# A change to a kernel

A Trainium2 kernel in raw Bass. Each change is traced through the code before it is run; then its result is given, and at the end why.

## The inputs

From the reference program:

~~~python
D_MODEL = 1024
BATCH = 1
SEQ = 512
DEPTH = 1
DEC_BATCH = 8
DEC_SEQ = 8
PAST_LEN = 4096
PAGE_SIZE = 128
N_HEADS = 8
HEAD_DIM = 64
D_ATTN = N_HEADS * HEAD_DIM
D_CONV = 512
CONV_W = 31
N_IDX_HEADS = 8
IDX_DIM = 32
TOPK_MAX = 256
D_FF = 2816
ROPE_THETA = 10000.0
EPS = 1e-6
Q_BLOCK = 128
IDX_W_SCALE = (N_IDX_HEADS * IDX_DIM) ** -0.5
SPLIT_SIZES = [D_CONV, D_CONV, D_ATTN, D_ATTN, D_ATTN, N_IDX_HEADS * IDX_DIM, IDX_DIM, N_IDX_HEADS, D_MODEL, D_MODEL]
P_IN = sum(SPLIT_SIZES)
SPLIT_AT = [int(i) for i in np.cumsum(SPLIT_SIZES)[:-1]]
kernel_name = "macaron_conv_dsa_hybrid_step"
_drawn_inputs = setup_inputs
def setup_inputs(seed: int = 0) -> dict:
    key = jax.random.key(seed)
    ks = jax.random.split(key, 32)
    n_pages = PAST_LEN // PAGE_SIZE
    n_phys = (DEC_BATCH * n_pages * 5) // 4
    def nrm(k, shape, scale):
        return jax.random.normal(k, shape, jnp.float32) * scale
    def gain(k, shape):
        return 1.0 + 0.05 * jax.random.normal(k, shape, jnp.float32)
    perm = jax.random.permutation(ks[6], n_phys)[:DEC_BATCH * n_pages]
    return {
        "x_prompt": nrm(ks[0], (BATCH, SEQ, D_MODEL), 1.0),
        "x_sample": nrm(ks[1], (DEC_BATCH, DEC_SEQ, D_MODEL), 1.0),
        "cache_k": nrm(ks[2], (DEPTH, n_phys, PAGE_SIZE, N_HEADS, HEAD_DIM), 1.0),
        "cache_v": nrm(ks[3], (DEPTH, n_phys, PAGE_SIZE, N_HEADS, HEAD_DIM), 1.0),
        "cache_idx_k": nrm(ks[4], (DEPTH, n_phys, PAGE_SIZE, IDX_DIM), 1.0),
        "state_conv": nrm(ks[5], (DEPTH, DEC_BATCH, CONV_W - 1, D_CONV), 0.5),
        "page_table": perm.reshape(DEC_BATCH, n_pages).astype(jnp.int32),
        "g_ffn1": gain(ks[7], (DEPTH, D_MODEL)),
        "w_ffn1_in": nrm(ks[8], (DEPTH, D_MODEL, 2 * D_FF), D_MODEL ** -0.5),
        "w_ffn1_out": nrm(ks[9], (DEPTH, D_FF, D_MODEL), D_FF ** -0.5),
        "g_mix": gain(ks[10], (DEPTH, D_MODEL)),
        "w_in": nrm(ks[11], (DEPTH, D_MODEL, P_IN), D_MODEL ** -0.5),
        "g_q": gain(ks[12], (DEPTH, HEAD_DIM)),
        "g_k": gain(ks[13], (DEPTH, HEAD_DIM)),
        "w_dw": nrm(ks[14], (DEPTH, CONV_W, D_CONV), CONV_W ** -0.5),
        "b_dw": nrm(ks[15], (DEPTH, D_CONV), 0.02),
        "g_cln": gain(ks[16], (DEPTH, D_CONV)),
        "b_cln": nrm(ks[17], (DEPTH, D_CONV), 0.02),
        "w_cout": nrm(ks[18], (DEPTH, D_CONV, D_MODEL), D_CONV ** -0.5),
        "w_aout": nrm(ks[19], (DEPTH, D_ATTN, D_MODEL), D_ATTN ** -0.5),
        "w_o": nrm(ks[20], (DEPTH, D_MODEL, D_MODEL), D_MODEL ** -0.5),
        "g_ffn2": gain(ks[21], (DEPTH, D_MODEL)),
        "w_ffn2_in": nrm(ks[22], (DEPTH, D_MODEL, 2 * D_FF), D_MODEL ** -0.5),
        "w_ffn2_out": nrm(ks[23], (DEPTH, D_FF, D_MODEL), D_FF ** -0.5),
    }
def setup_inputs(seed=0):
    import zlib
    import numpy as np
    out = dict(_drawn_inputs(seed))
    spreads = {}
    factors = {'g_q': 8.0, 'b_dw': 4.428, 'g_cln': 3.105, 'b_cln': 8.0, 'g_ffn2': 2.868}
    for name, (base, spread) in spreads.items():
        noise = np.random.default_rng([zlib.crc32(name.encode()), seed]).standard_normal(out[name].shape)
        drawn = base * np.exp(spread * noise) if base else spread * noise
        out[name] = __import__('jax').numpy.asarray(drawn.astype(out[name].dtype))
    for name, factor in factors.items():
        out[name] = (out[name] * factor).astype(out[name].dtype)
    return out
~~~

## The kernel

This version passes the check below. Parts that the changes do not touch are left out, as marked.

~~~python
from contextlib import ExitStack
import numpy as np
import concourse.bass as bass
from concourse import mybir
ALU = mybir.AluOpType
ACT = mybir.ActivationFunctionType
AX = mybir.AxisListType
F32 = mybir.dt.float32
F32R = mybir.dt.float32r
BF16 = mybir.dt.bfloat16
I32 = mybir.dt.int32
P = 128
D = 1024
SEQ, NSEQ, NEW = 512, 8, 8
NS = NSEQ * NEW
NT = NS + SEQ
HALF = NT // 2
KD = D // P
# ... lines 19 to 33 left out
RING = 6
# ... lines 35 to 48 left out
def constants():
# ... lines 50 to 57 left out
        half = d // 2
# ... lines 59 to 61 left out
    half, seq, qry = p % 32 // 16, 2 * (p // 32) + p % 16 // 8, p % 8
# ... lines 63 to 67 left out
    col = np.arange(32)
# ... lines 69 to 85 left out
def hybrid_step(nc, inp, con, out):
    ctx = ExitStack()
    with ctx:
        base0 = 16512
        used = {}
        def place(off, items):
            res = []
            for name, shape, dt in items:
                size = int(np.prod(shape[1:])) * (2 if dt == BF16 else 4)
                size = (size + 31) // 32 * 32
                assert off + size <= 229344, (name, off, size)
                res.append(nc.alloc_sbuf_tensor_at(name, list(shape), dt, offset=off))
                used[name] = (off, size)
                off += size
            return res, off
        (xT, h_hi, h_lo, w_raw, w_hi, w_lo, rstd, ident, ones, g1c, gmc, g2c, causal, ptile), arena = place(base0, [
            ("xT", (P, KD, NT), F32), ("h_hi", (P, KD, NT), F32R), ("h_lo", (P, KD, NT), F32R),
            ("w_raw", (P, 2, 1024), F32), ("w_hi", (P, 2, 1024), F32R), ("w_lo", (P, 2, 1024), F32R),
            ("rstd", (P, NT), F32), ("ident", (P, P), F32), ("ones", (P, P), F32),
            ("g1c", (P, KD), F32), ("gmc", (P, KD), F32), ("g2c", (P, KD), F32), ("causal", (P, P), F32),
            ("ptile", (P, 2), I32)])
# ... lines 107 to 113 left out
        (a_lo,), _ = place(used["aF"][0], [("a_lo", (P, KF, NT), F32R)])
        (lo2,), e_ = place(used["aF"][0] + (KF - 2) * NT * 4, [("lo2", (P, 1024), F32R)])
        assert e_ <= used["hrB"][0]
        (silu_g, ut2, wq, bh, bl), _ = place(used["g2c"][0] + used["g2c"][1], [
            ("silu_g", (P, 2, NT), F32), ("ut2", (P, 2, HALF), F32), ("wq", (P, 14, 1024), F32),
            ("bh", (P, 7, 4, HALF), F32R), ("bl", (P, 7, 4, HALF), F32R)])
        (blf,), _ = place(used["bl"][0], [("blf", (P, 7, 4, HALF), F32)])
        (wqr,), _ = place(used["wq"][0], [("wqr", (P, 14, 1024), F32R)])
        (silu_0,), e_ = place(used["bh"][0] + 6 * 4 * HALF * 4, [("silu_0", (P, 2, NT), F32)])
        assert e_ <= used["bl"][0]
        (a_hi,), _ = place(used["bh"][0], [("a_hi", (P, KF, NT), F32R)])
        (sq,), _ = place(arena, [("sq", (P, KD, NT), F32)])
# ... lines 126 to 132 left out
        (ring,), _ = place(used["vnp"][0], [("ring", (P, RING, 1024), F32)])
        (a1h, silu1, prod1), e_ = place(used["vnp"][0], [("a1h", (P, 8, SEQ), F32R), ("silu1", (P, 2, SEQ), F32), ("prod1", (P, 2, SEQ), F32)])
        assert e_ <= used["qTs"][0]
        (a1l,), _ = place(m1, [("a1l", (P, 8, SEQ), F32R)])
        (xs, hTs, tmps), e_ = place(used["S"][0], [("xs", (NS, D), F32), ("hTs", (P, KD, NS), F32), ("tmps", (NS, 512), F32)])
        assert e_ <= used["attT"][0]
        (xnp,), _ = place(used["h_hi"][0], [("xnp", (P, 4, D), F32)])
        (sqp,), _ = place(used["h_lo"][0], [("sqp", (P, KD, SEQ), F32)])
        (hfp,), _ = place(used["w_hi"][0], [("hfp", (P, 3, SEQ), F32)])
        (xg,), e_ = place(used["h_hi"][0], [("xg", (P, KD, SEQ), F32)])
        assert e_ <= used["h_lo"][0]
        (idxs, iros, qks, rt1s, rt2s), _ = place(m1, [
            ("idxs", (NS, 1, NI), F32), ("iros", (NS, 1, 12, ID), F32), ("qks", (NS, 2, DA), F32),
            ("rt1s", (NS, 2, H, 32), F32), ("rt2s", (NS, 2, H, 32), F32)])
        (U_p, yacc), _ = place(m1, [("U_p", (P, KC, CW - 1 + SEQ), F32), ("yacc", (P, KC, NT), F32)])
        (rp,), e_ = place(used["yacc"][0], [("rp", (P, 4, SEQ), F32)])
        (idxn,), _ = place(used["yacc"][0], [("idxn", (P, 4, NI), F32)])
        m2 = m1 + 4 * 2 * NT * 4
# ... lines 151 to 156 stand in the diff
        (c_hi, c_lo), _ = place(used["h_hi"][0], [("c_hi", (P, KC, NT), F32R), ("c_lo", (P, KC, NT), F32R)])
        (ikn,), _ = place(m1, [("ikn", (P, PAGE * ID), F32)])
        (qn,), _ = place(used["kTp"][0], [("qn", (P, 4, DA), F32)])
        (rt1, rt2), _ = place(used["qTp"][0], [("rt1", (P, 4, H, 32), F32), ("rt2", (P, 4, H, 32), F32)])
        (qk_sq,), _ = place(used["qTp"][0], [("qk_sq", (P, 4, DA), F32)])
        (qrep,), _ = place(used["S"][0], [("qrep", (NS, IH, 4, ID), F32)])
        (ikT, qbd, wst, relud), _ = place(m2, [
            ("ikT", (P, 2, 32, P), F32), ("qbd", (P, NSEQ, 2, P), F32), ("wst", (P, NSEQ, 2, 2, 32), F32), ("relud", (P, 4, 512), F32)])
        (relud2,), _ = place(used["kTp"][0], [("relud2", (P, 4, 512), F32)])
        (a_s, aTs), _ = place(used["qbd"][0], [("a_s", (NS, FF), F32), ("aTs", (P, KF, NS), F32)])
        (hns,), _ = place(used["a_s"][0], [("hns", (NS, D), F32)])
        (EQ, CUM, SEL), _ = place(m2, [("EQ", (P, WIDTH), F32), ("CUM", (P, WIDTH), F32), ("SEL", (P, WIDTH), F32)])
# ... lines 169 to 171 left out
        (RTi,), _ = place(used["S"][0], [("RTi", (P, 16, P), I32)])
        (adig, bdig, ohA, ohB), _ = place(m2, [
            ("adig", (P, 16, P), BF16), ("bdig", (P, 16, P), BF16), ("ohA", (P, 2, NPAGE, 16, 8), BF16), ("ohB", (P, 2, NPAGE, 16, 8), BF16)])
        (tmpi,), _ = place(used["ohA"][0], [("tmpi", (P, 16, P), I32)])
        (X, lblo, pgp), _ = place(used["ohB"][0] + used["ohB"][1], [("X", (P, NSEQ, P), F32), ("lblo", (P, 8, P), F32), ("pgp", (P, 64, 16), F32)])
        (bd,), _ = place(m2, [("bd", (P, P, 16), F32)])
        (dptb,), _ = place(used["ohA"][0] + used["tmpi"][1], [("dptb", (P, P, 16), F32)])
# ... lines 179 to 182 left out
        (kv, G, qb, kprod, sgb, U_s, nlog), _ = place(m2, [
            ("kv", (P, KV, 2, DA), F32), ("G", (P, 16, NS), F32), ("qb", (P, 4, DA), F32), ("kprod", (P, 2, DA), F32),
            ("sgb", (P, 2, NT), F32), ("U_s", (P, KC, NSEQ, CW - 1 + NEW), F32), ("nlog", (NS, H, NS), F32)])
# ... lines 186 to 191 left out
        (conv_mean, ysq), _ = place(used["sgb"][0], [("conv_mean", (P, NT), F32), ("ysq", (P, KC, NT), F32)])
# ... lines 193 to 204 left out
        (t_hi, t_lo), _ = place(used["vns"][0], [("t_hi", (P, KA, NT), F32R), ("t_lo", (P, KA, NT), F32R)])
        (m_hi, m_lo), _ = place(m2, [("m_hi", (P, KD, NT), F32R), ("m_lo", (P, KD, NT), F32R)])
# ... lines 207 to 209 left out
        (ropet, ropei), _ = place(lookups, [("ropet", (P, TB, HD), F32), ("ropei", (P, TB, ID), F32)])
# ... lines 211 to 216 stand in the diff
            if name not in sems:
                sems[name] = ctx.enter_context(nc.semaphore(name))
            return sems[name]
        block = ctx.enter_context(nc.Block())
        U_FFN = KD // 4 * 2 * (FF // 256) + 4 * 6
        U1, UA = 0, U_FFN
        NATIVE, N_RING = 40, 82
        SLOT = (4, 1, 3, 5, 0, 2)
        NB, NG = 16, 24
        WIDE = N_RING
        RING_AT = [i % 10 for i in range(WIDE)] + [i % RING for i in range(N_RING - WIDE)]
        def ring_slot(i):
            s = RING_AT[i]
            return ring[:, s, :] if s < RING else (w_raw, spare)[(s - RING) // 2][:, (s - RING) % 2, :]
        def ring_count(i):
# ... lines 232 to 238 stand in the diff
        UP = U2 + 4
# ... lines 240 to 265 left out
        STEP_0 = 11
# ... lines 267 to 272 stand in the diff
        def in_unit(i):
# ... lines 274 to 289 left out
        def keys_at(first, last):
            return [n for n in range(NS) if first <= KEYS[n] < last]
# ... lines 292 to 305 left out
        win_v = inp["w_in"].rearrange("o (k p) n -> p (o k) n", p=P)
        @block.sync
        def _(sp):
# ... lines 309 to 316 left out
            def load(u, src, slot, n):
                sp.wait_ge(S_("lo_ready"), u + 1)
                sp.sem_inc(S_("turns"), 1)
                dst = w_raw[:, slot, 0:n]
                sp.dma_start(dst.rearrange("p (k n) -> p k n", k=src.shape[1]), src).then_inc(S_(f"raw{slot}"), 16)
# ... lines 322 to 375 left out
            def query_load(n):
                if n >= 4:
                    sp.wait_ge(S_("kv_used"), n - 3)
                sp.dma_start(qb[:, n % 4, :], q_dram[n:n + 1, :].to_broadcast([P, DA])).then_inc(S_(f"qb{n % 4}"), 16)
            sent = [0]
# ... lines 381 to 400 left out
            def native_load(m, src, n):
                if m >= 6:
                    sp.wait_ge(S_("ring_used"), N_RING + m - 5)
                elif m in (1, 4):
                    sp.wait_ge(S_("lo_ready"), UA + (2 if m == 1 else 1))
                else:
                    sp.wait_ge(S_("unit_used"), UA + (1 if m in (0, 5) else 2))
                sp.dma_start(wn[:, SLOT[m % 6], 0:n].rearrange("p (k n) -> p k n", k=src.shape[1]), src).then_inc(S_(f"ring{m % RING}"), 16)
                queries(UA + m)
# ... lines 410 to 422 stand in the diff
                if n == 10:
                    sp.wait_ge(S_("qk_ready"), 3)
                    for b in range(4):
                        for key, src in (("k_", kn[:, b, :]), ("v_", vnp[:, b, :]), ("ik_", iro[:, b, 8, :])):
# ... lines 427 to 443 stand in the diff
            for i in range(4):
                for j in range(2):
                    load(UO + 2 * i + j, vo[:, 4 * j:4 * j + 4, i * 256:i * 256 + 256], j, 1024)
# ... lines 447 to 465 left out
        def _(pe):
# ... lines 467 to 471 left out
            def unit(u, slot, x_hi, x_lo, kc0, nk, half, first, last, between=None):
                pe.wait_ge(S_("lo_ready"), u + 3)
                hi = w_hi[:, slot, 0:nk * 256].rearrange("p (k n) -> p k n", k=nk)
                lo = w_lo[:, slot, 0:nk * 256].rearrange("p (k n) -> p k n", k=nk)
                for m in range(2):
                    if m and between:
                        between()
                    for k in range(nk):
                        for w, x, fst in ((hi, x_hi, True), (hi, x_lo, False), (lo, x_hi, False)):
                            for hf_ in range(2):
                                mm = pe.matmul(ps[:, 4 * half + 2 * m + hf_, 0:HALF], w[:, k, m * P:(m + 1) * P],
                                               x[:, kc0 + k, hf_ * HALF:(hf_ + 1) * HALF],
                                               start=(first and k == 0 and fst), stop=(last and k == nk - 1 and w is lo))
                mm.then_inc(S_("unit_used"), 1)
# ... lines 486 to 501 left out
            def stream_mm(bank, nk, n, x, k0, first, last):
                i = n_ring[0]
                pe.wait_ge(S_(f"ring{RING_AT[i]}"), ring_count(i))
                wt = ring_slot(i)[:, 0:nk * n].rearrange("p (k n) -> p k n", k=nk)
# ... lines 506 to 510 left out
            def prompt_unit(u, x_hi, x_lo, c0, kc0, nk, half, first, last):
                pe.wait_ge(S_("lo_ready"), u + 3)
                hi = w_hi[:, u % 2, 0:nk * 256].rearrange("p (k n) -> p k n", k=nk)
                lo = w_lo[:, u % 2, 0:nk * 256].rearrange("p (k n) -> p k n", k=nk)
                for m in range(2):
                    for k in range(nk):
                        for w, x, fst in ((hi, x_hi, True), (hi, x_lo, False), (lo, x_hi, False)):
                            mm = pe.matmul(ps[:, 2 * half + m, :], w[:, k, m * P:(m + 1) * P], x[:, kc0 + k, c0:c0 + SEQ],
                                           start=(first and k == 0 and fst), stop=(last and k == nk - 1 and w is lo))
                mm.then_inc(S_("unit_used"), 1)
            def rows_unit(u, slot, kc0):
                pe.wait_ge(S_("lo_ready"), u + 3)
# ... lines 523 to 529 stand in the diff
                                mm = pe.matmul(ps[:, 4 + 2 * m + hf_, 0:HALF], w[:, k, m * P:(m + 1) * P],
                                               x[:, kc0 + k, hf_ * HALF:(hf_ + 1) * HALF],
                                               start=(kc0 + k == 0 and fst), stop=(kc0 + k == KD - 1 and w is lo))
                mm.then_inc(S_("unit_used"), 1)
            def seventh(i, j):
                x = 4 if i % 2 else 2
# ... lines 536 to 542 stand in the diff
                    elif i == 2:
                        pe.wait_ge(S_("pong_free"), C_FFN + 1)
# ... lines 545 to 557 left out
                hi = left_hi(i, j).rearrange("p (k n) -> p k n", k=4)
                lo = (lo2[:, :] if (i, j) == (2, 0) else wqr[:, left(i, j), :]).rearrange("p (k n) -> p k n", k=4)
# ... lines 560 to 565 left out
            def last_unit(o):
                pe.wait_ge(S_("lo_ready"), UOUT + o + 3)
                kc0 = 4 * (o % 6)
                nk = min(4, KF - kc0)
                half = 1 - o // 6 % 2
                hi = wqr[:, 4 + o % 2, 0:nk * 256].rearrange("p (k n) -> p k n", k=nk)
                lo = wqr[:, 6 + o % 2, 0:nk * 256].rearrange("p (k n) -> p k n", k=nk)
# ... lines 573 to 652 left out
            for t in range(6):
                if t >= 2:
                    pe.wait_ge(S_("au_taken"), t - 1)
                for w in range(2):
                    for j in range(4 if t < 5 else 2):
                        if t < 5:
                            stream_mm(2 * (t % 2) + w, 2, 512, hTs, 2 * j, j == 0, j == 3)
# ... lines 660 to 666 stand in the diff
                        for j in range(4):
                            c = 4 * (f % 2) + j
                            mm = pe.transpose(ps[:, 6 + f % 2, j * P:(j + 1) * P], xnp[:, f // 2, c * P:(c + 1) * P], ident[:, :])
# ... lines 670 to 858 left out
            for g, n in enumerate((NI, DA, DA, DA)):
                for j in range(4):
# ... lines 861 to 867 left out
                    wt = wn[:, SLOT[(4 * g + j) % 6], 0:2 * n].rearrange("p (k n) -> p k n", k=2)
# ... lines 869 to 879 left out
                    mm.then_inc(S_("ring_used"), 1)
                    if g == 0 and j == 2:
                        mix_sums()
                    if g == 2:
                        if j == 0:
                            turn_index()
                        else:
# ... lines 887 to 894 stand in the diff
# ... lines 895 to 899 left out
# ... lines 900 to 916 stand in the diff
# ... lines 917 to 977 left out
            for n in range(N_MIX):
                def between():
                    if n in V_WITHIN:
                        values(V_WITHIN[n])
                    if n in (12, 13):
                        qk_turn(2 if n == 12 else 6)
# ... lines 984 to 990 stand in the diff
# ... lines 991 to 998 left out
# ... lines 999 to 1015 stand in the diff
# ... lines 1016 to 1087 left out
        def _(act):
# ... lines 1089 to 1196 left out
            def hi(u):
                split_hi(u, u % 2, n=usize(u), k=u // 2)
# ... lines 1199 to 1215 left out
            def prompt_norm(n, h_f):
                act.wait_ge(S_("ms_ready"), ROOT[f"prompt {n + 1}"])
                act.activation(rstd[:, NS:NT], rstd[:, NS:NT], ACT.Sqrt).then_inc(S_("root_ready"), 1)
                for k in range(KD):
                    act.wait_ge(S_("hf_ready"), KD * n + k + 1)
                    act.activation(h_hi[:, k, NS:NT], h_f(k), ACT.Copy).then_inc(S_("hhi_ready"), 1)
# ... lines 1222 to 1228 stand in the diff
                               ACT.Copy).then_inc(S_("xt_evac"), 1)
            act.wait_ge(S_("xt_evac"), 8)
            for k in range(KD):
                act.activation(sqp[:, k, :], xT[:, k, NS:NT], ACT.Square).then_inc(S_("sq_ready"), 1)
# ... lines 1233 to 1325 left out
            for g, (dst, n) in enumerate(((idxn, NI), (qn, DA), (kn, DA), (vnp, DA))):
                if g == 2:
                    evac_i()
                    act.wait_ge(S_("nat_evac"), 8)
# ... lines 1330 to 1339 stand in the diff
                        act.wait_ge(S_("ring_used"), N_RING + 4 * g + 4)
                    act.activation(dst[:, b, :], ps[:, (4 * g + b) % 8, 0:n], ACT.Copy, scale=rcol[:, b:b + 1]).then_inc(S_("nat_evac"), 1)
            def sigmoid(half):
                for m in range(2):
                    act.activation(halves(sgb[:, m, :]), pair_ps(half, m), ACT.Sigmoid).then_inc(S_("sgb_ready" if m == 0 else "mix_free"), 1)
            def fill(b):
# ... lines 1346 to 1348 left out
                act.activation((zq, zq2)[b % 2][:, :, :, 24:32], pT[:, :, :, t:t + 13:4].rearrange("p c h a -> p a c h"), ACT.Copy)\
                    .then_inc(S_("zq_ready"), 1)
# ... lines 1351 to 1367 stand in the diff
            act.wait_ge(S_("probsT_evac"), 2)
# ... lines 1369 to 1373 left out
# ... lines 1374 to 1379 stand in the diff
# ... lines 1380 to 1393 left out
            def state_out():
                act.wait_ge(S_("us_state"), 3 + 2 * KC)
                act.dma_start(out["conv_prompt"], unat[P - (CW - 1):P, 0, :]).then_inc(S_("unat_out"), 16)
                act.dma_start(out["conv_sample"][0, :, CW - 1 - NEW:CW - 1, :], unat[0:NS, 1, :]).then_inc(S_("unat_out"), 16)
            def qk_evac(f):
                act.wait_ge(S_("qkT_done"), f + 2)
# ... lines 1400 to 1418 stand in the diff
# ... lines 1419 to 1422 left out
            def gate_low(i):
                act.wait_ge(S_("gate_part"), i - 2)
# ... lines 1425 to 1431 stand in the diff
# ... lines 1432 to 1454 left out
            for i in range(35):
# ... lines 1456 to 1469 left out
                if i - 1 in HALF_AT[3:-1:4]:
# ... lines 1471 to 1484 stand in the diff
# ... lines 1485 to 1523 left out
        def _(dve):
# ... lines 1525 to 1534 left out
            def split_lo(u, slot, n=1024):
                dve.wait_ge(S_("hi_ready"), u + 1)
                dve.tensor_tensor(w_lo[:, slot, 0:n], w_raw[:, slot, 0:n], w_hi[:, slot, 0:n].bitcast(F32), ALU.subtract)\
                    .then_inc(S_("lo_ready"), 1)
            def add_squares(s, base, k0):
# ... lines 1540 to 1546 left out
# ... lines 1547 to 1553 stand in the diff
# ... lines 1554 to 1556 left out
                if (i, j) == (2, 0):
                    dve.wait_ge(S_("unit_used"), U2 + 3 + 3)
                    dve.tensor_tensor(lo2[:, :], wq[:, s, :], left_hi(i, j).bitcast(F32), ALU.subtract).then_inc(S_("lo_ready"), 1)
                    return
# ... lines 1561 to 1567 stand in the diff
                dve.wait_ge(S_("hi_ready"), UOUT + o + 1)
                if o < 2:
                    dve.wait_ge(S_("unit_used"), product(NP, 2 + o) + 3)
                dve.tensor_tensor(wqr[:, 6 + o % 2, 0:n], wq[:, 8 + o % 2, 0:n], wqr[:, 4 + o % 2, 0:n].bitcast(F32), ALU.subtract).then_inc(S_("lo_ready"), 1)
# ... lines 1572 to 1582 left out
                    dve.tensor_tensor(blf[:, j, :, :], blf[:, j, :, :], by_token(hf_), ALU.mult).then_inc(S_("hf_ready"), 1)
                def difference(j, a, b, n):
                    dve.wait_ge(S_("hf_ready"), 2 * KD + n)
                    dve.tensor_tensor(blf[:, j, :, :], blf[:, a, :, :], blf[:, b, :, :], ALU.subtract).then_inc(S_("hf_ready"), 1)
# ... lines 1587 to 1600 left out
                dve.sem_inc(S_("ping_free"), 1)
# ... lines 1602 to 1622 left out
                    dve.sem_inc(S_("pong_free"), 1)
# ... lines 1624 to 1670 left out
            dve.sem_inc(S_("lo_ready"), 2)
            dve.sem_inc(S_("unit_used"), 2)
# ... lines 1673 to 1711 left out
                    dve.tensor_tensor(h_lo[:, k, NS:NT], h_f[:, k % 3, :], h_hi[:, k, NS:NT].bitcast(F32), ALU.subtract).then_inc(S_("h_ready"), 1)
# ... lines 1713 to 1829 left out
                dve.sem_inc(S_("pong_free"), 1)
# ... lines 1831 to 1847 left out
            def u_part(pr, m):
# ... lines 1849 to 1853 left out
                link(dve.tensor_tensor(U_p[:, ch, CW - 1:CW - 1 + HALF - NS], sg[:, 0, NS:HALF], a[:, 0, NS:HALF], ALU.mult))
                dve.tensor_tensor(U_p[:, ch, CW - 1 + HALF - NS:CW - 1 + SEQ], sg[:, 1, :], a[:, 1, :], ALU.mult).then_inc(S_("u_ready"), 1)
# ... lines 1856 to 1862 stand in the diff
# ... lines 1863 to 2072 left out
            def choose(b, first, last):
                nk = P * (b + 1)
                Sb = bias_new[:, b - 1, 0:nk]
                settle()
                for r in range(first, last):
                    lk(dve.max(m8[:, :], Sb))
                    lk(dve.match_replace(Sb, m8[:, :], Sb, TAKEN))
                if last == TOPK_P // 8:
                    link(dve.tensor_scalar(Sb, Sb, 2 * BARRED, OFF, ALU.is_ge, ALU.mult))
            msq = small[:, 8:8 + 4 * H]
            def prompt_qk(w):
# ... lines 2084 to 2093 left out
                v4 = src[:, :, :].rearrange("p b (h two d) -> p b h two d", two=2, d=32)
# ... lines 2095 to 2101 stand in the diff
            dve.wait_ge(S_("ring_used"), N_RING + NB)
            link(dve.memset(U_p[:, :, 0:CW - 1], 0.0))
            u_pair(0)
# ... lines 2105 to 2114 left out
            choose(1, 3, 7)
# ... lines 2116 to 2125 stand in the diff
                dve.sem_inc(S_("turns"), 1)
# ... lines 2127 to 2132 left out
            def own_heads(g):
                dve.wait_ge(S_("pv_used"), 8 * g + 8)
# ... lines 2135 to 2144 stand in the diff
                if j:
# ... lines 2146 to 2155 left out
            def conv_sample(k, b):
                u = U_s[:, k, 4 * b:4 * b + 4, 0:CW]
                taps = bass.AP(tensor=u.tensor, offset=u.offset, ap=[u.ap[0], [CW - 1 + NEW, 4], [1, NEW], [1, CW]])
                wk = wconv[:, k, :].unsqueeze(1).unsqueeze(1).to_broadcast([P, 4, NEW, CW])
                settle()
                lk(dve.tensor_tensor(window, taps, wk, ALU.mult))
                lk(dve.tensor_reduce(ys[:, k, 4 * b:4 * b + 4, :], window, AX.X, ALU.add))
                if b == 1:
                    link(dve.tensor_scalar(yacc[:, k, 0:NS], yacc[:, k, 0:NS], bconv[:, k:k + 1], None, ALU.add))
# ... lines 2165 to 2178 left out
            for i in range(33):
# ... lines 2180 to 2185 left out
                if i == 1:
                    dve.wait_ge(S_("kv_out"), 16 * 12)
                    dve.wait_ge(S_("qkT_evac"), 10)
# ... lines 2189 to 2196 stand in the diff
                dve.wait_ge(S_("parts_hi"), k + 1)
                dve.tensor_tensor(t_lo[:, k, :], attT[:, k, :], t_hi[:, k, :].bitcast(F32), ALU.subtract).then_inc(S_("t_ready"), 1)
# ... lines 2199 to 2240 left out
            for pr in range(4):
                split_lo(UO + 2 * pr + 1, 1)
                if pr:
                    low(2 * pr - 2)
                    low(2 * pr - 1)
                    add_squares(lambda k: sq[:, k, :], 2 * KD, 2 * pr - 2)
# ... lines 2247 to 2252 stand in the diff
            low(KD - 2)
# ... lines 2254 to 2259 left out
        def _(pool):
            def split_lo(u, slot, n):
                pool.wait_ge(S_("hi_ready"), u + 1)
                pool.tensor_tensor(w_lo[:, slot, 0:n], w_raw[:, slot, 0:n], w_hi[:, slot, 0:n].bitcast(F32), ALU.subtract)\
                    .then_inc(S_("lo_ready"), 1)
# ... lines 2265 to 2286 left out
            def lo(u):
                split_lo(u, u % 2, usize(u))
# ... lines 2289 to 2305 left out
            sent = [0]
# ... lines 2307 to 2314 left out
            def gather_values(j):
                if j < 3:
                    pool.wait_ge(S_("kv_used"), V_KEYS[j])
                else:
                    pool.wait_ge(S_("pv_used"), j - 2)
                for a in range(4):
                    t = value_token(4 * (j // 2) + a)
                    pool.indirect_dma_start(kv[:, V_SLOT[j % 3] + a // 2, a % 2, :], None, rows[1], bass.IndirectOffsetOnAxis(ap=idxT[:, j % 2, t:t + 1], axis=0))\
                        .then_inc(S_(f"kv_in{V_SEM[j % 3]}"), 16)
# ... lines 2324 to 2342 left out
            while sent[0] < NS:
                if sent[0] == ROWS_SCALED:
                    pool.wait_ge(S_("rcol_ready"), 2)
                    pool.wait_ge(S_("xg_ready"), KD)
# ... lines 2347 to 2366 stand in the diff
                split_lo(u, u % 2, 1024)
            def left_sums(i):
# ... lines 2369 to 2372 left out
                    pool.wait_ge(S_("w11_in"), w11_count(1))
# ... lines 2374 to 2380 stand in the diff
                if i > 1:
                    pool.wait_ge(S_("unit_used"), product(i - 1, 2) + 3)
                pool.tensor_tensor(wq[:, S2, :], wq[:, S1, :], wq[:, A11, :], ALU.subtract).then_inc(S_("wsum_ready"), 1)
                pool.tensor_tensor(a21, wq[:, A11, :], a21, ALU.subtract).then_inc(S_("wsum_ready"), 1)
# ... lines 2385 to 2400 left out
def kernel(**inputs):
# ... lines 2402 to 2404 left out
    arrays, inp, con, out = {}, {}, {}, {}
    for name in _IN:
# ... lines 2407 to 2410 left out
        inp[name] = nc.dram_tensor(name, a.shape, mybir.dt.from_np(a.dtype), kind="ExternalInput").ap()
    for name, a in constants().items():
        arrays["c_" + name] = a
        con[name] = nc.dram_tensor("c_" + name, a.shape, F32, kind="ExternalInput").ap()
    for name, shape, _ in _OUT:
# ... lines 2416 to 2419 left out
~~~

## The check

Each version is built for the chip and then run in the instruction-level simulator with its race detector on. The run must end, and the outputs must be finite and agree with the reference within bounds. A version can fail by a data race, a semaphore race, a deadlock, NaN or inf, wrong values, a read of memory that it has not written, or a refusal by the build. The simulator fills memory that was never written with NaN and refuses most reads of bytes that still belong to an earlier tile. The race detector takes semaphore waits and drains, with what follows from them, as order. Queue order serves between TensorE's matmuls and transposes, except in the row-tile case below; on another engine it does not order a compute instruction's write after an earlier compute instruction's read, whatever the distance. It also counts as data races, when nothing orders them, two engines on one PSUM bank and 32-partition quadrant, reads included; two matmuls from different row tiles of one tiling mode into one bank and quadrant; and two Pool instructions in which different Q7 cores both read or both write the same 16 partitions, the cores being counted from each operand's start partition. A wait on an engine's compute instruction covers its earlier compute instructions. Most reads of SBUF or PSUM bytes last written under another tensor's name are refused, padding included.

## Change 1, to the kernel above

~~~diff
--- before.py
+++ after.py
@@ -151,6 +151,7 @@
         assert e_ <= m2
         (kn,), _ = place(used["yacc"][0], [("kn", (P, 4, DA), F32)])
         (gate_a,), _ = place(used["h_lo"][0], [("gate_a", (P, 4, 2, NT), F32)])
+        (x_hi,), _ = place(used["xT"][0], [("x_hi", (P, KD, NT), F32R)])
         (spare,), _ = place(used["w_lo"][0], [("spare", (P, 2, 1024), F32)])
         (wn,), _ = place(used["w_raw"][0], [("wn", (P, 6, 1024), F32)])
         (h32,), _ = place(used["h_lo"][0], [("h32", (P, KD, NT), F32)])
@@ -211,6 +212,7 @@
         ps = ctx.enter_context(nc.psum_tensor("ps", [P, 8, 512], F32))
         q_dram = nc.dram_tensor("q_scratch", (NS, DA), F32, kind="Internal").ap()
         wi_dram = nc.dram_tensor("wi_scratch", (NS, IH), F32, kind="Internal").ap()
+        x_dram = nc.dram_tensor("x_scratch", (P, KD, NT), F32, kind="Internal").ap()
         gate_dram = nc.dram_tensor("gate_scratch", (8, P, 2 * NT), F32, kind="Internal").ap()
         sems = {}
         def S_(name):
@@ -232,7 +234,7 @@
             return 16 * (RING_AT[:i + 1].count(RING_AT[i]))
         def native_count(m):
             return 16 * (RING_AT.count(m % RING) + m // RING + 1)
-        UM = UA
+        UM = UA + 24
         UO = UM + 8
         U2 = UO + 8
         NP = FF // 256 - 1
@@ -267,6 +269,7 @@
         FILL_AT = {2 * b - STEP_0 - 2: b for b in range(7, 16)}
         HEADS_AT = {8 * g + 8 - STEP_0: g for g in range(1, 4)}
         V_SLOT, V_SEM, V_KEYS = (4, 0, 2), (4, 5, 0), (60, 62, 64)
+        HI_AT = {3: 16, 5: 17, 9: 18, 11: 19, 15: 20, 17: 21, 21: 22, 25: 23}
         HALF_AT = (0, 2, 3, 4, 6, 8, 9, 10, 12, 14, 15, 16, 18, 20, 22, 24, 25, 26, 28, 30)
         THIRDS = ((0, 4), (4, 8), (8, 11))
         OUT_TILES = ((1, 2), (3, 4), (0,))
@@ -410,13 +413,24 @@
             for g, (col, n) in enumerate(((COL_I, NI), (COL_Q, DA), (COL_K, DA), (COL_V, DA))):
                 for j in range(4):
                     native_load(4 * g + j, win_v[:, 2 * j:2 * j + 2, col:col + n], 2 * n)
+                    if 4 * g + j == 6:
+                        sp.wait_ge(S_("iTp_ready"), 1)
+                        sp.wait_ge(S_("ping_free"), 17)
+                        sp.wait_ge(S_("pong_free"), 17)
+                    for k in {6: (0, 1, 2), 7: (3, 4, 5), 8: (6, 7)}.get(4 * g + j, ()):
+                        sp.dma_start(x_dram[:, k, :], xT[:, k, :]).then_inc(S_("x_moved"), 16)
             for m in range(NB, NATIVE):
                 n = m - NG
                 if n < 0:
                     col = ((COL_B, COL_A)[m % 4 // 2]) + 256 * ((m - NB) // 4)
                 else:
                     col = (COL_GC, COL_GA)[n // 8] + 256 * (n % 8 // 2)
-                native_load(m, win_v[:, 4 * (m % 2):4 * (m % 2) + 4, col:col + 256], 1024)
+                if m < NB + 2:
+                    sp.wait_ge(S_("ring_used"), N_RING + (11, 14)[m - NB])
+                load(UA + m - NB, win_v[:, 4 * (m % 2):4 * (m % 2) + 4, col:col + 256], m % 2, 1024)
+                while m < NB + 2 and sent[0] < (62, NS)[m - NB]:
+                    query_load(sent[0])
+                    sent[0] += 1
                 if m == 22:
                     for b in range(2):
                         sp.dma_start(stn[:, b, :], inp["state_conv"][0, 4 * b:4 * b + 4].rearrange("s t c -> (s t) c")).then_inc(S_("state_in"), 16)
@@ -427,17 +441,17 @@
                             sp.dma_start(out[key + "prompt"][P * b:P * (b + 1)], src).then_inc(S_("kv_out"), 16)
             vc = inp["w_cout"].rearrange("o (k p) n -> p (o k) n", p=P)
             va = inp["w_aout"].rearrange("o (k p) n -> p (o k) n", p=P)
-            sp.wait_ge(S_("ring_used"), N_RING + 35)
             load(UM, va[:, :, 0:256], 0, 1024)
-            sp.wait_ge(S_("ring_used"), N_RING + 38)
             load(UM + 1, va[:, :, 256:512], 1, 1024)
-            sp.wait_ge(S_("ring_used"), N_RING + NATIVE)
+            sp.wait_ge(S_("unit_used"), UM - 1 + 3)
             for i in range(4):
                 sp.wait_ge(S_("gate_saved"), 16 * (i + 6))
                 sp.dma_start(gate_a[:, i, :, :].rearrange("p m n -> p (m n)"), gate_dram[4 + i]).then_inc(S_("gate_last_in" if i == 3 else "gate_a_in"), 16)
             load(UM + 2, va[:, :, 512:768], 0, 1024)
             load(UM + 3, va[:, :, 768:1024], 1, 1024)
             for i in range(4):
+                for k in (2 * i, 2 * i + 1):
+                    sp.dma_start(xT[:, k, :], x_dram[:, k, :]).then_inc(S_("x_moved"), 16)
                 load(UM + 4 + i, vc[:, :, 256 * i:256 * i + 256], i % 2, 1024)
             vo = inp["w_o"].rearrange("o (k p) n -> p (o k) n", p=P)
             v1 = inp["w_ffn2_in"].rearrange("o (k p) n -> p (o k) n", p=P)
@@ -523,7 +537,7 @@
                 hi = w_hi[:, slot, :].rearrange("p (k n) -> p k n", k=4)
                 lo = w_lo[:, slot, :].rearrange("p (k n) -> p k n", k=4)
                 for k in range(4):
-                    pe.wait_ge(S_("h_ready"), KD + kc0 + k + 1)
+                    pe.wait_ge(S_("h_ready"), 2 * KD + kc0 + k + 1)
                     for m in range(2):
                         for w, x, fst in ((hi, h_hi, True), (hi, h_lo, False), (lo, h_hi, False)):
                             for hf_ in range(2):
@@ -536,7 +550,7 @@
                 bank = (x, 6, x, 6, x, 0, x)[j]
                 pe.wait_ge(S_("lo_ready"), made(product(i, j)) + 3)
                 if i == 1:
-                    pe.wait_ge(S_("h_ready"), 2 * KD + j + 1)
+                    pe.wait_ge(S_("h_ready"), 3 * KD + j + 1)
                 if j == 0:
                     if i == 1:
                         pe.wait_ge(S_("ping_free"), C_FFN + 1)
@@ -660,7 +674,7 @@
                         else:
                             stream_mm(2 * (t % 2) + w, 4, 256, hTs, 4 * j, j == 0, j == 1)
                 if t == 0:
-                    pe.wait_ge(S_("xp_in"), 64)
+                    pe.wait_ge(S_("x_moved"), 64)
                     for f in range(8):
                         if f >= 2:
                             pe.wait_ge(S_("xt_evac"), f - 1)
@@ -887,8 +901,8 @@
                             prompt_dots(8 * (j - 1), 8 * j)
             pe.wait_ge(S_("nat_evac"), 12)
             def mix_unit(n, between=None):
-                if n == 0:
-                    pe.wait_ge(S_("hf_ready"), 2 * KD)
+                if n < 2:
+                    pe.wait_ge(S_("h_ready"), KD + 4 * n + 4)
                 if n == 2:
                     pe.wait_ge(S_("nat_evac"), 16)
                 if n == 4:
@@ -900,17 +914,7 @@
                 if n >= 10 and n % 2 == 0:
                     pe.wait_ge(S_("mix_free"), n // 2 - 2)
                 half = 1 if n in (2, 3) else 0
-                pe.wait_ge(S_(f"ring{(NB + n) % RING}"), native_count(NB + n))
-                wt = wn[:, SLOT[(NB + n) % 6], :].rearrange("p (k n) -> p k n", k=4)
-                for m in range(2):
-                    if m and between:
-                        between()
-                    for k in range(4):
-                        for hf_ in range(2):
-                            mm = pe.matmul(ps[:, 4 * half + 2 * m + hf_, 0:HALF], wt[:, k, m * P:(m + 1) * P],
-                                           h32[:, 4 * (n % 2) + k, hf_ * HALF:(hf_ + 1) * HALF],
-                                           start=(n % 2 == 0 and k == 0), stop=(n % 2 == 1 and k == 3))
-                mm.then_inc(S_("ring_used"), 1)
+                unit(UA + n, n % 2, x_hi, h_lo, 4 * (n % 2), 4, half, n % 2 == 0, n % 2 == 1, between)
             def values(j):
                 b, c = j // 2, j % 2
                 g, r = b // 4, b % 4
@@ -984,7 +988,7 @@
                 mix_unit(n, between)
                 if n == 4:
                     logits_turn()
-                if n == 6:
+                if n == 7:
                     probs_turn()
                 for j in V_AFTER.get(n, ()):
                     values(j)
@@ -999,17 +1003,19 @@
             pe.wait_ge(S_("us_state"), 3 + 2 * KC)
             def gate_half(n, m):
                 if m == 0:
-                    pe.wait_ge(S_(f"ring{(NB + n) % RING}"), native_count(NB + n))
+                    pe.wait_ge(S_("lo_ready"), UA + n + 3)
                 if n % 2 == 0:
                     pe.wait_ge(S_("mix_free" if m else "sgb_ready"), n // 2 - 2)
-                wt = wn[:, SLOT[(NB + n) % 6], :].rearrange("p (k n) -> p k n", k=4)
+                hi = w_hi[:, n % 2, :].rearrange("p (k n) -> p k n", k=4)
+                lo = w_lo[:, n % 2, :].rearrange("p (k n) -> p k n", k=4)
                 for k in range(4):
-                    for hf_ in range(2):
-                        mm = pe.matmul(ps[:, 2 * m + hf_, 0:HALF], wt[:, k, m * P:(m + 1) * P],
-                                       h32[:, 4 * (n % 2) + k, hf_ * HALF:(hf_ + 1) * HALF],
-                                       start=(n % 2 == 0 and k == 0), stop=(n % 2 == 1 and k == 3))
+                    for w, x, fst in ((hi, x_hi, True), (hi, h_lo, False), (lo, x_hi, False)):
+                        for hf_ in range(2):
+                            mm = pe.matmul(ps[:, 2 * m + hf_, 0:HALF], w[:, k, m * P:(m + 1) * P],
+                                           x[:, 4 * (n % 2) + k, hf_ * HALF:(hf_ + 1) * HALF],
+                                           start=(n % 2 == 0 and k == 0 and fst), stop=(n % 2 == 1 and k == 3 and w is lo))
                 if m == 1:
-                    mm.then_inc(S_("ring_used"), 1)
+                    mm.then_inc(S_("unit_used"), 1)
                 elif n % 2 == 1:
                     mm.then_inc(S_("gate_part"), 1)
             steps = [(b, h) for b in range(4) for h in range(H)]
@@ -1222,7 +1228,7 @@
             act.wait_ge(S_("const_in"), 32)
             sample_norm(0)
             for b in range(4):
-                act.dma_start(xnp[:, b, :], inp["x_prompt"][P * b:P * (b + 1)]).then_inc(S_("xp_in"), 16)
+                act.dma_start(xnp[:, b, :], inp["x_prompt"][P * b:P * (b + 1)]).then_inc(S_("x_moved"), 16)
             for f in range(8):
                 act.wait_ge(S_("xt_done"), f + 1)
                 act.activation(xT[:, 4 * (f % 2):4 * (f % 2) + 4, NS + P * (f // 2):NS + P * (f // 2 + 1)], ps[:, 6 + f % 2, :].rearrange("p (j n) -> p j n", j=4),
@@ -1330,10 +1336,21 @@
                     act.activation(qk_sq[:, :, :], qn[:, :, :], ACT.Square).then_inc(S_("nat_squares"), 1)
                     for j in range(3):
                         relu(8 * j, 8 * j + 8)
+                        if j < 2:
+                            act.wait_ge(S_("x_moved"), 64 + 16 * KD)
+                            for k in range(4 * j, 4 * j + 4):
+                                act.wait_ge(S_("hf_ready"), KD + k + 1)
+                                act.activation(x_hi[:, k, :], h32[:, k, :], ACT.Copy).then_inc(S_("hhi_ready"), 1)
                     act.wait_ge(S_("pscore_used"), 24)
                 if g == 0:
                     act.wait_ge(S_("rcol_ready"), 1)
+                if g == 3:
+                    act.wait_ge(S_("ring_used"), N_RING + 12)
+                    hi(UA)
                 for b in range(4):
+                    if g == 3 and b == 3:
+                        act.wait_ge(S_("ring_used"), N_RING + 15)
+                        hi(UA + 1)
                     if b < 3:
                         act.wait_ge(S_("nat_done"), 3 * g + b + 1)
                     else:
@@ -1351,17 +1368,24 @@
             def qk_root(w):
                 act.wait_ge(S_("ms_ready"), ROOT["qk"[w]])
                 act.activation(small[:, 8:8 + 4 * H], small[:, 8:8 + 4 * H], ACT.Sqrt).then_inc(S_("root_ready"), 1)
+            hi(UA + 2)
+            hi(UA + 3)
             for pr in range(2):
-                act.wait_ge(S_("ring_used"), N_RING + NB + 4 * pr + 2)
+                act.wait_ge(S_("unit_used"), UA + 4 * pr + 1 + 3)
                 if pr == 1:
                     act.wait_ge(S_("u_ready"), 2)
                 sigmoid(0)
                 if pr == 0:
                     qk_root(0)
+                    for n in (4, 5, 6):
+                        hi(UA + n)
+            hi(UA + 7)
             act.wait_ge(S_("shift_ready"), 1)
             for h in range(H):
                 act.activation(L[:, h, :], L[:, h, :], ACT.Exp, scale=HD ** -0.5, bias=small[0:NS, 40 + h:41 + h],
                                accum_out=small[0:NS, 50 + h:51 + h]).then_inc(S_("exp_ready"), 1)
+            hi(UA + 8)
+            hi(UA + 9)
             act.wait_ge(S_("logitsT_done"), 2)
             act.activation(pT[:, :, :, :], ps[:, 5:7, :].rearrange("p c (h q) -> p c h q", h=H), ACT.Copy).then_inc(S_("probsT_evac"), 1)
             act.activation(pnT[:, :, :], ps[0:NS, 7, :].rearrange("p (h q) -> p h q", h=H), ACT.Copy).then_inc(S_("probsT_evac"), 1)
@@ -1374,6 +1398,7 @@
             act.activation(qk_sq[:, :, :], kn[:, :, :], ACT.Square).then_inc(S_("nat_squares"), 1)
             act.wait_ge(S_("u_ready"), 4)
             act.activation(gpack[:, :, :].rearrange("p k (s t) -> p k s t", s=NSEQ), U_s[:, :, :, CW - 1:CW - 1 + NEW], ACT.Copy).then_inc(S_("us_state"), 1)
+            hi(UA + 10)
             qk_root(1)
             def save_gate(i):
                 act.wait_ge(S_("sgb_ready"), i + 3)
@@ -1400,19 +1425,22 @@
                 act.activation((qTp, kTp)[f // 4][:, :, P * (f % 4):P * (f % 4 + 1)], ps[:, 6 + f % 2, :].rearrange("p (j n) -> p j n", j=4), ACT.Copy)\
                     .then_inc(S_("qkT_evac"), 1)
             for i in range(3):
-                act.wait_ge(S_("ring_used"), N_RING + NG + 2 * i + 2)
+                act.wait_ge(S_("unit_used"), UA + 2 * i + 9 + 3)
                 act.wait_ge(S_("gate_saved"), 16 * i + 16)
                 sigmoid(0)
+                hi(UA + 2 * i + 11)
                 save_gate(i)
                 if i == 0:
                     fill(2)
                     fill(3)
+                    hi(UA + 12)
                     state_evac()
                 if i == 1:
                     fill(4)
                     for f in range(4):
                         qk_evac(f)
                     fill(5)
+                    hi(UA + 14)
                     state_new()
                     qk_evac(4)
                     qk_evac(5)
@@ -1425,7 +1453,7 @@
                 act.wait_ge(S_("gate_saved"), 16 * i + 16)
                 act.activation(halves(sgb[:, 0, :]), pair_ps(0, 0), ACT.Sigmoid).then_inc(S_("sgb_ready"), 1)
             def gate_high(i):
-                act.wait_ge(S_("ring_used"), N_RING + NG + 2 * i + 2)
+                act.wait_ge(S_("unit_used"), UA + 2 * i + 9 + 3)
                 act.activation(halves(sgb[:, 1, :]), pair_ps(0, 1), ACT.Sigmoid).then_inc(S_("mix_free"), 1)
                 save_gate(i)
             def pexp(i):
@@ -1471,14 +1499,14 @@
                     gate_high(3 + HALF_AT.index(i - 1) // 4)
                 if i == 33:
                     gate_high(7)
+                if i in HI_AT:
+                    hi(UA + HI_AT[i])
                 if i == 27:
-                    act.wait_ge(S_("ring_used"), N_RING + 36)
                     hi(UM)
             act.wait_ge(S_("atts_evac"), 1)
             act.wait_ge(S_("patt_evac"), 16)
             for k in range(KA):
                 act.activation(t_hi[:, k, :], attT[:, k, :], ACT.Copy).then_inc(S_("parts_hi"), 1)
-            act.wait_ge(S_("ring_used"), N_RING + 39)
             hi(UM + 1)
             for k in range(KC):
                 act.wait_ge(S_("xc_ready"), k + 1)
@@ -1547,7 +1575,7 @@
                 else:
                     link(ins)
             def low(k):
-                dve.wait_ge(S_("hhi_ready"), KD + 1 + k + 1)
+                dve.wait_ge(S_("hhi_ready"), 2 * KD + 1 + k + 1)
                 dve.scalar_tensor_tensor(out=h_lo[:, k, :], in0=xT[:, k, :], scalar=g2c[:, k:k + 1], in1=h_hi[:, k, :].bitcast(F32), op0=ALU.mult, op1=ALU.subtract)\
                     .then_inc(S_("h_ready"), 1)
             def left_low(i, j):
@@ -1561,7 +1589,7 @@
                 dve.wait_ge(S_("wsum_ready"), wsums(i) + (3, 2, 4, 4, 4, 4, 4)[j])
                 dve.tensor_tensor(wqr[:, s, :], wq[:, s, :], left_hi(i, j).bitcast(F32), ALU.subtract).then_inc(S_("lo_ready"), 1)
             def block_low(j):
-                dve.wait_ge(S_("hhi_ready"), 2 * KD + 1 + j + 1)
+                dve.wait_ge(S_("hhi_ready"), 3 * KD + 1 + j + 1)
                 dve.tensor_tensor(bl[:, j, :, :], blf[:, j, :, :], bh[:, j, :, :].bitcast(F32), ALU.subtract).then_inc(S_("h_ready"), 1)
             def out_low(o):
                 n = 512 if o % 6 == 5 else 1024
@@ -1856,7 +1884,7 @@
             def u_pair(pr):
                 dve.wait_ge(S_("sgb_ready"), pr + 1)
                 dve.wait_ge(S_("mix_free"), pr + 1)
-                dve.wait_ge(S_("ring_used"), N_RING + NB + 4 * pr + 4)
+                dve.wait_ge(S_("unit_used"), UA + 4 * pr + 3 + 3)
                 for m in range(2):
                     u_part(pr, m)
                 dve.wait_ge(S_("u_ready"), 2 * pr + 2)
@@ -2095,7 +2123,7 @@
                 cs = [ropetp[:, 1:TB, c:c + 32].unsqueeze(2).to_broadcast([P, 4, H, 32]) for c in (0, 32)]
                 rope(v4[:, :, :, 0, :], v4[:, :, :, 1, :], v4[:, :, :, 0, :], v4[:, :, :, 1, :], cs[0], cs[1], rt1[:, :, :, :], rt2[:, :, :, :])
                 dve.sem_inc(S_("qk_ready"), 1)
-            late = keys_at(UA + 12, UM + NATIVE)
+            late = keys_at(UA + 12, UA + NATIVE)
             for n in late:
                 key_logits(n)
             prompt_qk(0)
@@ -2116,10 +2144,15 @@
             dve.wait_ge(S_("exp_ready"), H)
             lk(dve.reciprocal(sm, sm))
             dve.tensor_tensor(L[:, :, :], L[:, :, :], sm.unsqueeze(2).to_broadcast([NS, H, TOPK_S + NS]), ALU.mult).then_inc(S_("shift_ready"), 1)
+            u_pair(1)
+            def gate_lo(n):
+                dve.wait_ge(S_("lo_ready"), UA + n + 2)
+                split_lo(UA + n, n % 2)
             choose(1, 7, 16)
+            gate_lo(10)
             choose(2, 0, 2)
-            u_pair(1)
             prompt_qk(1)
+            gate_lo(12)
             def prompt_mask(b, n, t):
                 nk = P * (b + 1)
                 dve.wait_ge(S_("plog_done"), n + 1)
@@ -2135,10 +2168,13 @@
                 if g == 0:
                     dve.wait_ge(S_("gain_in"), 16 * 11)
                 dve.tensor_tensor((mz if g < 2 else mzb)[:, g % 2, :], ps[:, 4, :], headmask[:, :], ALU.mult).then_inc(S_("mz_ready"), 1)
-            choose(2, 2, 16)
-            choose(3, 0, 2)
+            choose(2, 2, 8)
+            gate_lo(13)
+            choose(2, 8, 16)
             own_heads(0)
-            choose(3, 2, 16)
+            gate_lo(14)
+            choose(3, 0, 6)
+            gate_lo(15)
             ys = yacc[:, :, 0:NS].rearrange("p k (s t) -> p k s t", s=NSEQ)
             window = G[:, :, :].rearrange("p a b -> p (a b)")[:, 0:4 * NEW * CW].rearrange("p (s t j) -> p s t j", s=4, t=NEW)
             def conv_tap(j):
@@ -2189,8 +2225,12 @@
                     dve.wait_ge(S_("us_state"), 2 * KC + 1)
                 if 1 <= i < 32:
                     conv_tap(i - 1)
-                if 1 <= i < 16 and i % 2:
-                    conv_sample(i // 4, i // 2 % 2)
+                if 2 <= i < 22 and i % 2 == 0:
+                    choose(3, 5 + i // 2, 6 + i // 2)
+                if i - 1 in HI_AT:
+                    gate_lo(HI_AT[i - 1])
+                if 15 <= i < 31 and i % 2:
+                    conv_sample((i - 15) // 4, (i - 15) // 2 % 2)
                 if i == 26:
                     sample_heads()
             for k in range(KA):
@@ -2247,6 +2287,8 @@
                 split_lo(UO + 2 * pr + 2, 0)
                 dve.wait_ge(S_("unit_used"), UO + 2 * pr + 4)
                 for m in range(2):
+                    if pr == 0 and m == 0:
+                        dve.wait_ge(S_("x_moved"), 64 + 2 * 16 * KD)
                     xm = halves(xT[:, 2 * pr + m, :])
                     ins = dve.tensor_tensor(xm, xm, pair_ps(1 - pr % 2, m), ALU.add)
                     ins.then_inc(S_("x_updated" if m == 0 else "o_free"), 1)
@@ -2347,20 +2389,38 @@
                     pool.wait_ge(S_("sums_ready"), 2)
                     for k in range(KD):
                         pool.tensor_tensor(h32[:, k, NS:NT], xg[:, k, :], rstd[:, NS:NT], ALU.mult).then_inc(S_("hf_ready"), 1)
+                if 52 <= sent[0] < 56:
+                    for k in range(2 * sent[0] - 104, 2 * sent[0] - 102):
+                        pool.wait_ge(S_("hhi_ready"), KD + 1 + k + 1)
+                        pool.tensor_tensor(h_lo[:, k, :], h32[:, k, :], x_hi[:, k, :].bitcast(F32), ALU.subtract).then_inc(S_("h_ready"), 1)
+                if sent[0] == 60:
+                    pool.wait_ge(S_("ring_used"), N_RING + 13)
+                    lo(UA)
                 gather()
-            for j in range(3):
-                gather_values(j)
+            pool.wait_ge(S_("ring_used"), N_RING + NB)
+            lo(UA + 1)
+            lo(UA + 2)
             pool.wait_ge(S_("logits_ready"), NS + 1)
             pool.memset(zq[:, :, :, :], 0.0).then_inc(S_("zq_zero"), 1)
+            gather_values(0)
+            lo(UA + 3)
+            lo(UA + 4)
+            gather_values(1)
+            lo(UA + 5)
+            gather_values(2)
+            lo(UA + 6)
             pool.wait_ge(S_("shift_ready"), 1)
             pool.memset(zq2[:, :, :, :], 0.0).then_inc(S_("zq_zero"), 1)
+            for n in range(7, 10):
+                lo(UA + n)
             for j in range(3, 32):
+                if j == 5:
+                    pool.wait_ge(S_("lo_ready"), UA + 11 + 2)
+                    lo(UA + 11)
                 gather_values(j)
             gates = gate_dram.rearrange("(g i) p n -> g p i n", g=2)
             pool.wait_ge(S_("lo_ready"), UM + 2)
             for u in range(UM, UO + 1):
-                if u < UM + 2:
-                    pool.wait_ge(S_("ring_used"), N_RING + (37 if u == UM else 40))
                 if u == UM + 2:
                     pool.wait_ge(S_("patt_evac"), 16)
                     pool.dma_start(gate_c[:, :, :, :].rearrange("p i m n -> p i (m n)"), gates[0]).then_inc(S_("gate_c_in"), 16)
@@ -2374,7 +2434,7 @@
                 if i > 1:
                     pool.wait_ge(S_("unit_used"), product(i - 1, 1) + 3)
                 if i == 2:
-                    pool.wait_ge(S_("h_ready"), 2 * KD + 7)
+                    pool.wait_ge(S_("h_ready"), 3 * KD + 7)
                 pool.tensor_tensor(wq[:, S1, :], a21, a22, ALU.add).then_inc(S_("wsum_ready"), 1)
                 pool.wait_ge(S_("w11_in"), w11_count(i))
                 pool.wait_ge(S_("wsum_ready"), wsums(i) + 1)
~~~

### Trace

1. The hunks, in the diff's order.
   - `x_hi` (F32R) is laid over `xT`, and DRAM `x_dram` is added. UM becomes UA+24, and `HI_AT` is new.
   - SP saves `xT` at native trips 6, 7 and 8. It loads B/A/gate weights through `load` into `w_raw`, sends the remaining queries, loads `gate_a` behind `unit_used`, and reloads `xT`.
   - PE: `h_ready` thresholds rise by KD. `xp_in` becomes `x_moved`. Mix and gate units take three products. `probs_turn` moves from n=6 to n=7.
   - ACT: writes `x_hi` and adds `hi(UA+n)` calls.
   - DVE: `hhi_ready` thresholds shift. `u_pair(1)`, `choose` and `conv_sample` move. `gate_lo` is added.
   - Pool: writes `h_lo` from `h32` and `x_hi`, and takes part of the low splits.

2. `xT` under two names. The save reads `xT[:, k, :]`, eight DMAs of 16. The prompt loads give 64, so ACT's wait for `64 + 16 * KD` = 192 means the whole save has landed. Only then is `x_hi[:, k, :]` written. The eight reloads reach 64+256=320, which DVE awaits before `xm` is used. Could a reload overwrite `x_hi` while a gate reads it? SP first waits `unit_used` >= UM-1+3. Two start-up increments plus UA+24 units give UM+2, exactly that value, and the last `gate_half` increments only at m=1. All readers are done. `x_dram` writes are also behind ACT's 192.

3. `h_lo` shares bytes with `h32`. Pool, at `sent` 52 to 55, handles k=(0,1) through (6,7), waits `hhi_ready` KD+1+k+1, and writes each slice at the address it reads. ACT's read of that `h32` slice carries the awaited increment. The previous `low(k)` threshold, KD+1+k+1, shows that KD+1 increments precede; the eight new ones move `low` to 2KD+1 and `block_low` to 3KD+1. `h_ready` likewise had KD: the mix units wait KD+4 and KD+8, and later users move by KD. All printed counts agree.

4. Do the new weight loads overwrite native weights? `wn` has six slots over `w_raw`, `w_hi` and `w_lo`, with `SLOT` (4,1,3,5,0,2).
   - Slot 0, raw 0: last m=10, wait 11.
   - Slot 1, raw 1: last m=13, wait 14.
   - Slot 2, `w_hi` 0: last m=11, wait 12.
   - Slot 3, `w_hi` 1: last m=14, wait 15.
   - Slot 4, `w_lo` 0: last m=12, wait 13.
   - Slot 5, `w_lo` 1: last m=15, wait NB=16.
   
   Each wait in the diff matches its last reader.

5. Low-split order across engines. Pool makes n=0..9, DVE 10, Pool 11, DVE 12..15, then DVE 16..23. `gate_lo(n)` waits `lo_ready` UA+n+2, the value after n-1. Pool's wait for 11 is UA+13, the value after 10. At the end Pool waits UM+2, after n=23. No two increments of `lo_ready` here can exchange places.

6. `x_moved` waits: 64, 192, 320. The save comes after `ping_free` and `pong_free` reach 17, late in the work, and the reload comes after all gate units. No later DMA can fill an earlier threshold.

7. Does the softmax chain cycle? Unit 4 is followed by `logits_turn`. ACT runs `hi(7)` before waiting `shift_ready`; that needs unit 5, whose low split Pool makes before its own `shift_ready` wait. Pool's lo(7) follows shift_ready 1. ACT's `hi(9)` comes after the exponentials and needs unit 7, which precedes `probs_turn`; ACT then awaits `logitsT_done`. DVE's `u_pair(1)` needs unit 7 after the normalised `L`. The printed links run forward. The place of `logits_ready` NS+1 relative to `u_pair(0)` is left out.

8. Attention steps. `HALF_AT` finishes unit 14 at step 2, 15 at 4, 16 at 8, 17 at 10, 18 at 14, 19 at 16, 20 at 20, 21 at 24, and 22 at 26. ACT's `hi(16)` at 3 follows unit 14. DVE splits at 4 and PE uses it at 6. Middle: `hi(20)` at 15, split at 16, use at 18. Last: `hi(23)` at 25, split at 26, use at 28. `hi(UM)` at 27 follows unit 22. The order holds.

9. `choose(3, ...)` runs 0 to 6 before the loop, then one round at even i from 2 to 20, rounds 6 to 15. The final call has `last` 16, as the removed call had. Head steps for b=3 begin at 24, so the bias is complete. `conv_sample` at i=15,17,...,29 gives k=0..3 with b=0,1, eight calls. Its `window` is in `G`; any other use of `G` near `sample_heads` is left out.

10. SP stops after native load 6 at `sp.wait_ge(S_("iTp_ready"), 1)`, before loads 7 and 8 are issued. Does that semaphore need PE's `turn_index`, called only after m=8? If its first increment is the evacuation of that turn, SP, PE and ACT wait in a ring. The line that increments `iTp_ready` is left out, as are the bodies of `turn_index` and `evac_i`. The name alone does not fix its first producer, so this stays open as the main doubt.

11. Queries. After load(UA), SP sends up to number 61, needing `kv_used` 58. Pool stops at `sent` 60 for lo(UA), after keys 0..59 were gathered, so 58 is reachable. Numbers 62 and 63 need 60 at most. Load(UA+1) comes before those two, so the printed order has no loop. DVE's `KEYS` schedule, which decides whether keys from 52 onward wait on indexing, is left out.

12. Operands. `x_hi` and `h_lo` are F32R in SBUF for PE. Pool touches only SBUF. The Trainium skill's PSUM page says the first matmul of a group clears a bank's bits across the quadrants it writes; each output has its own bank, and `start` stands only on the first hi-by-hi product at k=0 of the even unit, so later products accumulate.

13. Weighing. Printed counts, slot ownership and name changes close. The riskiest new access is the reload of `xT` over `x_hi`, closed by `sp.wait_ge(S_("unit_used"), UM - 1 + 3)`. The open place is SP's `iTp_ready` wait, which would deadlock if its first increment follows `turn_index`; no printed line shows that. The forecast is a pass, with deadlock the leading alternative.

Verdict before the run: it passes the check (chance of passing: 60 in 100).

### Result

The version deadlocked.

~~~text
DeadlockException: Deadlock detected!
simulate(): machine quiescent with 44 timeline(s) still parked — deadlock:
  core 0 I-10414: parked on SemWait { wait: SyncWait { sync_type: semaphore, id: 205, ant_name: Some("plog_used"), wait_mode: sem_ge_imm, wait_value: Some(3), wait_reg: None }, receive_overhead_ns: 8 }
  core 0 I-13383: parked on SemWait { wait: SyncWait { sync_type: semaphore, id: 130, ant_name: Some("kv_out"), wait_mode: sem_ge_imm, wait_value: Some(192), wait_reg: None }, receive_overhead_ns: 11 }
  core 0 I-15378: parked on SemWait { wait: SyncWait { sync_type: semaphore, id: 196, ant_name: Some("pv_used"), wait_mode: sem_ge_imm, wait_value: Some(15), wait_reg: None }, receive_overhead_ns: 8 }
  core 0 I-4898: parked on SemWait { wait: SyncWait { sync_type: semaphore, id: 205, ant_name: Some("plog_used"), wait_mode: sem_ge_imm, wait_value: Some(3), wait_reg: None }, receive_overhead_ns: 29 }
[cut]
~~~

## Trying a fix

The message parks I-13383 on `kv_out` for 192, which is DVE's printed wait for `16 * 12` at `i == 1`. The two `plog_used` waits for 3 and the `pv_used` wait for 15 are likely stalled behind it. SP issues those twelve DMAs at `n == 10`, m=34, after the changed `load(UA + m - NB, ...)`. That load, u=UA+18, waits `lo_ready` UA+19, the count after split 16. The change placed split 16 in DVE's trip i=4, behind the i=1 wait, so SP and DVE wait on each other. The twelve DMAs must be issued before any load that needs a split inside the loop. At `n == 9` load UA+17 needs only split 15, made before the loop. Dropping or delaying DVE's wait could expose the source tiles.

~~~diff
--- before.py
+++ after.py
@@ -435,5 +435,5 @@
                     for b in range(2):
                         sp.dma_start(stn[:, b, :], inp["state_conv"][0, 4 * b:4 * b + 4].rearrange("s t c -> (s t) c")).then_inc(S_("state_in"), 16)
-                if n == 10:
+                if n == 9:
                     sp.wait_ge(S_("qk_ready"), 3)
                     for b in range(4):
~~~

After load UA+17 SP needs only `qk_ready` 3, likely completed by `prompt_qk(1)`, which precedes `gate_lo(12)`. The twelve DMAs then land, DVE passes i=1 and split 16 frees load UA+18. Their sources, count of 192 and guards stay the same. The risk is a later fault hidden by the deadlock, in the loop's gate splits, the moved `conv_sample` calls or the reload of `xT`; the printed order there closes, so a pass is likelier. Chance of passing: 70 in 100.

The patched version passed the check.

The run confirms that issuing the `kv_out` stores at `n == 9` ends the wait cycle, and that no second fault lay behind it in the simulator; the patched version was not run on a chip. The patch cures the fault: the stores and their guards stay, and nothing of the change is given up. That `qk_ready` 3 is completed by `prompt_qk(1)` was a guess at left-out lines, marked likely.

## Why change 1 failed

The rule is that a queue runs in order, so whatever a load waits for also holds back the stores issued behind it. Before the change, the load at m = 34 waited for `ring_used` N_RING+29, that is, for unit 12, which PE used before the attention steps. No DVE split stood in that path. The Trainium skill's page on debugging hangs lists unsatisfiable semaphore waits as a cause, so a chip would hang too (not run).

The trace in hindsight. Step 8 went wrong. It ran the attention loop and wrote "DVE splits at 4 and PE uses it at 6" and "The order holds", without visiting DVE's own wait at i = 1, which is printed in the kernel just above that hunk's lines. Nor did any step ask which SP load stands before the `kv_out` stores. Step 5 checked that `lo_ready` increments could not change places, but not what the u+1 in `load` needs. Evaluating it at n = 10 leads to a split that DVE makes after that wait, all from printed lines.

Step 10 made `iTp_ready` the main doubt. The patched version keeps that wait and runs to the end, so in the simulator it is not a fault. Step 13 was therefore wrong too: it called that wait the open place, while the cycle stood in printed lines elsewhere. The counts in steps 2, 3, 4, 9 and 11 stand on recount.

To carry over. When loads on a queue gain a new wait, check each later instruction on that queue: find what the load now needs, and whether its producer first waits for something issued behind that load.
